# A change to a kernel

A Trainium2 kernel in raw Bass. Each change is traced through the code before it is run; then its result is given, and at the end why.

## The inputs

From the reference program:

~~~python
D_MODEL = 1024
BATCH = 1
SEQ = 512
DEPTH = 1
MEM_LEN = 256
RET_HEADS = 4
RET_HEAD_DIM = 128
RET_WIDTH = RET_HEADS * RET_HEAD_DIM
DIFF_HEADS = 4
DIFF_HALF_DIM = 64
DIFF_V_DIM = 2 * DIFF_HALF_DIM
DIFF_WIDTH = DIFF_HEADS * DIFF_V_DIM
MIX_WIDTH = RET_WIDTH + DIFF_WIDTH
IN_COLS = 4 * RET_WIDTH + 3 * DIFF_WIDTH
MEM_HEADS = 4
MEM_HEAD_DIM = D_MODEL // MEM_HEADS
D_FF = 2816
CHUNK = 128
Q_BLOCK = 128
EPS = 1e-6
NEG_BIG = -1e30
NEG_INF = -1e30
BIG = 1e30
NSA_HEADS = 16
NSA_GROUPS = 4
NSA_HPG = NSA_HEADS // NSA_GROUPS
NSA_DH = 64
NSA_SCALE = NSA_DH ** -0.5
CMP_BLOCK = 32
CMP_STRIDE = 16
CMP_HIDDEN = 128
SEL_BLOCK = 64
SEL_TOPK = 16
N_LOCAL_FORCED = 2
WINDOW = 512
SEL_QBLOCK = 32
WIN_QBLOCK = 128
ML_HEADS = 4
ML_DH = 128
ML_CHUNK = 64
CONV_WIDTH = 4
MEM_DH = 128
MEM_SCALE = MEM_DH ** -0.5
D_FF_2 = -(-8 * D_MODEL // (3 * 256)) * 256
N_BRANCH = 3
NSA_Q = NSA_HEADS * NSA_DH
NSA_KV = NSA_GROUPS * NSA_DH
ML_W = ML_HEADS * ML_DH
def setup_inputs(seed=0):
    out = dict(first_inputs(seed))
    for name, value in second_inputs(seed + 1).items():
        if name != "x":
            out[name + "_2"] = value
    return out
def setup_inputs(seed=0):
    import zlib
    import numpy as np
    out = dict(_drawn_inputs(seed))
    spreads = {}
    factors = {'norm_ffn1': 3.304,
     'ret_norm': 5.545,
     'diff_q_norm': 4.184,
     'diff_k_norm': 4.155,
     'diff_norm': 3.497,
     'norm_mem_q': 8.0,
     'norm_mem_kv': 8.0,
     'mem_q_norm': 8.0,
     'mem_k_norm': 8.0,
     'norm_ffn2': 6.054,
     'cmp_pe_k_2': 64.0,
     'ml_conv_b_2': 28.545,
     'g_mem_2': 5.377,
     'cmp_w1_k_2': 5.018,
     'cmp_w2_k_2': 5.064,
     'cmp_pe_v_2': 8.0,
     'ml_head_g_2': 8.0}
    for name, (base, spread) in spreads.items():
        noise = np.random.default_rng([zlib.crc32(name.encode()), seed]).standard_normal(out[name].shape)
        drawn = base * np.exp(spread * noise) if base else spread * noise
        out[name] = __import__('jax').numpy.asarray(drawn.astype(out[name].dtype))
    for name, factor in factors.items():
        out[name] = (out[name] * factor).astype(out[name].dtype)
    return out
~~~

## The kernel

This version passes the check below. Parts that the changes do not touch are left out, as marked.

~~~python
from contextlib import ExitStack, contextmanager
import numpy as np
import concourse.bass as bass
from concourse import mybir
F32 = mybir.dt.float32
F32R = mybir.dt.float32r
ACT = mybir.ActivationFunctionType
ALU = mybir.AluOpType
AX = mybir.AxisListType
P = 128
D = 1024
T = 512
M = 256
KD = D // P
TT = T // P
MT = M // P
FF = 2816
KF = FF // P
# ... lines 19 to 21 left out
CMP_L, CMP_S, CMP_N = 32, 16, 31
GATE_COLS = 56
GROUPS = 4
# ... lines 25 to 28 left out
EARLY = ((6, (0, 1)), (4, (2, 3)), (1, ()))
# ... lines 30 to 55 left out
LONGER = (KD, 3 * KD)
# ... lines 57 to 70 left out
KV1 = dict(products=16, splits=16, highs=16, pieces=2, free0=2, free1=2, free2=2, free3=2, free4=1, free5=1, free6=1, free7=2, sqs=1, rcp=1, rinv=1,
           turned=1, dve=2)
MEMA = dict(products=16, splits=16, highs=16, free0=4, free1=4, free2=4, free4=4, free5=4, free6=8, free7=4, stats=4,
            spreads=4, sqs=4, rcp=4, rinv=4, normed=4, scores=8, negmax=8, dve=20, probs=8, turned=8, outs=8, hhis=KD,
            hlos=KD, plows=3, xs=8, squares=KD, sums=KD - 1, cleared=1)
# ... lines 76 to 89 stand in the diff
ML_NORM = dict(sqs=4, stats=4, rcp=4, rinv=4, spreads=4, cats=4)
KV2 = dict(products=8, free2=1, free6=1, free4=1, free5=1)
MEM2 = dict(products=4, splits=4, highs=4, free0=2, free1=2, scores=8, free4=4, free5=4, negmax=8, dve=16, probs=8,
# ... lines 93 to 113 left out
    def at(self, name, more=0):
        value = self.base.get(name, 0) + more
        if self.turn is not None and self.events.get(name, 0):
            value = self.turn * self.events[name] + value
        return value
# ... lines 119 to 131 left out
def build(nc, xT, memT, mem2T, par, con, tab, headtab, w8, w7, w4, gatew, cmpw1, cmpw2, outT):
    with ExitStack() as ctx:
        def sb(name, *shape):
            return ctx.enter_context(nc.sbuf_tensor(name, [P, *shape], F32))
        def sbr(name, *shape):
            return ctx.enter_context(nc.sbuf_tensor(name, [P, *shape], F32R))
        def sem(name):
            return ctx.enter_context(nc.semaphore(name))
        bank = [ctx.enter_context(nc.psum_tensor(f"bank{b}", [P, 512], F32)) for b in range(8)]
        x = sb("x", KD, T)
        hhi, hlo = sbr("hhi", KD, T), sbr("hlo", KD, T)
        def twofold(name, *shape):
            with nc.sbuf_tensor(name + "_r", [P, *shape], F32R) as rounded:
                pass
            return sb(name, *shape), rounded
        hid, hid_r = twofold("hid", KF, T)
        with nc.sbuf_tensor("bigr", [P, KD, T], F32R) as bigr:
# ... lines 149 to 155 left out
        consts = sb("consts", K_BASE)
        tables, tables_r = twofold("tables", NTAB)
        gate_w = sb("gate_w", KD, GATE_COLS)
        w2 = sb("w2", P + 64)
# ... lines 160 to 166 stand in the diff
        PT, PT_r = twofold("PT", TT, T)
        sc = sb("sc", 2, T)
        ex = sb("ex", 3, T)
        lanes = sb("lanes", 64)
# ... lines 171 to 176 left out
        big8 = big[:, :].rearrange("p (k t) -> p k t", k=KD)
# ... lines 178 to 183 left out
        sqh = silu[:, 1:3, :]
        PTc = o_sb[:, 1, :]
        exs = [ex[:, 0, :], ex[:, 1, :], ex[:, 2, :], o_sb[:, 0, :]]
        w1k, w1v = w1c[:, 0:CMP_L // 2, :], w1c[:, CMP_L // 2:CMP_L, :]
# ... lines 188 to 194 stand in the diff
        vb_all = hid[:, 16:18, :].rearrange("p a (b c) -> p (a b) c", c=2 * P)
        rows = hid[:, 18:22, :]
        PTr = hid[:, 8:12, :]
# ... lines 198 to 232 left out
        lprod = lanes[:, 18:20]
        maxs = lanes[:, 20:22]
# ... lines 235 to 242 stand in the diff
        gain = sb("gain", KD)
        warm = sb("warm", 16)
        least_square = sb("least_square", HEADS, TT)
        sum_square = sb("sum_square", TT)
# ... lines 247 to 256 left out
        twins = sem("key_twins_copied")
        decays = sem("decay_strip_loaded")
        stored = sem("stored")
        free = [sem(f"bank{b}_free") for b in range(8)]
        products = sem("panel_products")
        stats = sem("sums_over_partitions")
        scores = sem("scores_made")
# ... lines 264 to 276 left out
        xs = sem("x_tiles")
        negmaxs = sem("negated_maxima")
# ... lines 279 to 284 stand in the diff
        cats = sem("head_outputs")
        mems = sem("memory_normed")
        pads = sem("padding_zeroed")
        dves = sem("vector_steps")
# ... lines 289 to 297 left out
        highs = sem("panel_high_parts")
        splits = sem("panels_split")
# ... lines 300 to 312 left out
        def _(sp):
            n = Counts()
            panel = {8: 0, 7: 0, 4: 0}
            source = {8: w8, 7: w7, 4: w4}
            before = RING
            for phase, (turns, events, ktiles) in enumerate(STREAM):
                c = slots_used(len(ktiles))
                per = {k: ktiles.count(k) for k in set(ktiles)}
                first = 0
                if events is KV1:
                    for p in range(16):
# ... lines 324 to 326 left out
                        src = w8[first_k:first_k + 12, :, 2 * (p % 4):2 * (p % 4) + 2, :]
                        for h in range(2):
                            part = src[6 * h + w:6 * h + w + 2].rearrange("b p k c -> p b (k c)")
                            dst = slot[p % RING][:, 4 * h:4 * h + 4, :].rearrange("p (b k) c -> p b (k c)", b=2)
                            sp.dma_start(dst, part).then_inc(loaded[p % RING], 16)
# ... lines 332 to 334 left out
                if events is KV2 or events is MEM2:
                    for p in range(events["products"]):
                        sp.wait_ge(products, n.at("products", p + 1 - RING))
                        if events is MEM2:
                            src, dst = w8[panel[8] + 3 * p], slot[p % RING][:, :, :]
                        elif p < 4:
                            src, dst = w8[panel[8] + 36 + 3 * p + 1], slot[p % RING][:, :, :]
                        else:
                            first_v, q = panel[8] + 36 + 2, p - 4
                            src = w8[first_v:first_v + 10:3, :, 2 * q:2 * q + 2, :].rearrange("h p k c -> p h (k c)")
                            dst = slot[p % RING][:, :, :].rearrange("p (h k) c -> p h (k c)", h=HEADS)
                        sp.dma_start(dst, src).then_inc(loaded[p % RING], 16)
# ... lines 347 to 350 left out
                if events is MEMA:
                    for p in range(16):
                        sp.wait_ge(splits, n.at("splits", p + 1 - RING))
                        src = w8[panel[8] + (6 * (p // 2) + 2 + p % 2 if p < 8 else 16 + p)]
                        sp.dma_start(slot[p % RING][:, :, :], src).then_inc(loaded[p % RING], 16)
# ... lines 356 to 359 left out
                if events is ML:
                    for p in range(16):
                        sp.wait_ge(products, n.at("products", p + 1 - RING))
                        dst = slot[p % RING][:, :, :]
                        if 2 <= p < 6:
                            first_v = panel[8] + 2
                            src = w8[first_v:first_v + 13:4, :, 2 * (p - 2):2 * (p - 2) + 2, :].rearrange("h p k c -> p h (k c)")
                            dst = dst.rearrange("p (h k) c -> p h (k c)", h=HEADS)
                        else:
                            c = p if p < 2 else p - 4
                            src = w8[panel[8] + 4 * (c // 3) + (0, 1, 3)[c % 3]]
                        sp.dma_start(dst, src).then_inc(loaded[p % RING], 16)
# ... lines 372 to 375 left out
                if events is NSA:
                    for p in range(16):
                        sp.wait_ge(products, n.at("products", p + 1 - RING))
                        dst = slot[p % RING][:, :, :]
                        if 3 <= p < 7:
                            first_v = panel[8] + 3
                            src = w8[first_v:first_v + 13:4, :, 2 * (p - 3):2 * (p - 3) + 2, :].rearrange("h p k c -> p h (k c)")
# ... lines 383 to 389 stand in the diff
                    n.past(events)
                    continue
                if events is MIX:
                    at = panel[8]
                    for p in range(36):
                        sp.wait_ge(products, n.at("products", p + 1 - RING))
                        dst, i, d = slot[p % RING][:, :, :], (p - 8) // 5, (p - 8) % 5
                        if p < 8:
                            step = 4 if p < 4 else 3
                            first_v = at + 2 + (0 if p < 4 else 16)
                            src = w8[first_v:first_v + 3 * step + 1:step, :, 2 * (p % 4):2 * (p % 4) + 2, :]
                            src = src.rearrange("h p k c -> p h (k c)")
                            dst = dst.rearrange("p (h k) c -> p h (k c)", h=HEADS)
                        elif p < 28:
                            src = w8[at + (16 + 3 * i + d if d < 2 else 4 * i + (0, 1, 3)[d - 2])]
                        else:
                            src = w8[at + p]
                        sp.dma_start(dst, src).then_inc(loaded[p % RING], 16)
# ... lines 408 to 411 left out
                if phase == 0:
                    for j in range(c):
                        sp.dma_start(slot[j][:, 0:8, :], w8[j]).then_inc(loaded[j], 16)
                    n.past(events)
                    panel[8] += c
                    first = 1
                with n.turns(sp, turns - first, events) as i:
                    for j, k in enumerate(ktiles):
# ... lines 420 to 422 left out
                        src = source[k][bass.ds(at, 1)].rearrange("a p k c -> p (a k) c")
                        sp.dma_start(slot[s][:, 0:k, :], src).then_inc(loaded[s], 16)
# ... lines 425 to 434 left out
        def _(pool):
# ... lines 436 to 440 left out
            def add_square(k, parity, width=T):
                pool.wait_ge(squares, n.at("squares", k + 1))
                pool.wait_ge(sums, n.at("sums", k))
                pool.tensor_tensor(ssum[:, 0:width], ssum[:, 0:width], sq[:, parity, 0:width],
                                   ALU.add).then_inc(sums, 1)
# ... lines 446 to 450 left out
            def split(nth, j, product=None, kt=KD, load=1, halves=False, pieces=1, pair=None):
# ... lines 452 to 456 left out
                if product != "act":
                    pool.tensor_tensor(high, w, nought.unsqueeze(2).to_broadcast([P, KD, P]), ALU.add).then_inc(highs, 1)
                pool.wait_ge(highs, n.at("highs", nth + 1))
                if halves:
                    pool.tensor_tensor(low[:, 0:4, :], w[:, 0:4, :], high[:, 0:4, :].bitcast(F32),
                                       ALU.subtract).then_inc(longer, 1)
                    w, high, low = w[:, 4:kt, :], high[:, 4:kt, :], low[:, 4:kt, :]
                step = kt // pieces
# ... lines 465 to 469 left out
                pool.tensor_tensor(low, w, high.bitcast(F32), ALU.subtract).then_inc(splits, 1)
# ... lines 471 to 596 left out
        def _(pe):
            n = Counts()
            def panel(j, out, moving, stationary_tokens=False, k0=0, ks_=KD, start=True, stop=True, load=1):
# ... lines 600 to 642 left out
            def emptied(b, more=0):
                pe.wait_ge(free[b], n.at(f"free{b}", more))
# ... lines 645 to 683 left out
                    tile_columns(k, events.get("free3", 0))
# ... lines 685 to 1314 left out
            def sparse_panel(c, a, b, ahead={}):
                p, out = c if c < 3 else c + 4, bank[c % 2][:, :]
                high, low = (parts[p % 2][:, part, :, :] for part in range(2))
                if a == 0:
                    pe.wait_ge(splits, n.at("splits", ahead.get("splits", 0) + p + 1))
# ... lines 1320 to 1332 left out
            pe.wait_ge(shifted, 16 * 2 * (GROUPS + 1))
# ... lines 1334 to 1342 left out
            pe.matmul(bank[3][:, 0:GROUPS * CMP_N], w2[:, 0:P], hidk, start=True, stop=True).then_inc(stats, 1)
# ... lines 1344 to 1351 left out
            def next_panel(c, a, b):
                out, (high, low) = bank[c][:, :], (parts[c][:, part, :, :] for part in range(2))
                if a == 0:
                    pe.wait_ge(splits, n.at("splits", NSA["splits"] + c + 1))
# ... lines 1356 to 1362 left out
            def sparse_values(q, a, b):
                high, low = (parts[(3 + q) % 2][:, part, :, :] for part in range(2))
                if a == 0:
                    pe.wait_ge(splits, n.at("splits", 3 + q + 1))
                for m in range(a, b):
# ... lines 1368 to 1374 stand in the diff
                                   start=(q == 0 and m < 16 and m % 4 == 0), stop=(q == 3 and m >= 16 and j == 1))
                if b == 24:
                    mm.then_inc(products, 1)
            def woven(first, count, piece):
                while count:
                    p, a = divmod(first, 24)
                    b = min(24, a + count)
# ... lines 1382 to 1397 stand in the diff
                emptied(2, 1 + 2 * g)
                for t in range(TT):
                    mm = pe.transpose(bank[2][:, t * P:(t + 1) * P], ssum[:, t * P:(t + 1) * P], ident)
                mm.then_inc(cturned, 1)
            def sparse_scores(s):
                g, pair, br, row = s // 16, s // 8 % 2, s // 4 % 2, s % 4
# ... lines 1404 to 1413 stand in the diff
                    emptied((6, 3)[odd], s)
                    for b in range(s % 4 + 1):
                        mm = pe.transpose(bank[(6, 3)[odd]][:, b * P:(b + 1) * P],
                                          exs[(2 * s + odd) % 4][:, b * P:(b + 1) * P], ident)
                    mm.then_inc(turned, 1)
            def sparse_out(c):
                g, pair, br = c // 4, c // 2 % 2, c % 2
                out = bank[(7, 2)[pair]]
                emptied(6, 4 * c + 4)
# ... lines 1423 to 1429 stand in the diff
                for j in range(TT):
                    for odd in range(2):
                        mm = pe.matmul(out[64 * odd:64 * odd + 64, j * P:T],
                                       v_sparse[:, j, g * P + 64 * br:g * P + 64 * br + 64], PTs[odd][:, j, j * P:T],
# ... lines 1434 to 1438 left out
            sparse_panel(2, 12, 24)
            woven(0, 20, sparse_values)
# ... lines 1441 to 1447 stand in the diff
                    if g == GROUPS - 1 and s < STEPS:
                        woven(3 * p + 2 * nth, 2 - nth, next_panel)
                    elif s < 5:
                        woven(values_done, fill[nth], sparse_values)
# ... lines 1452 to 1455 left out
                    if nth == 0:
                        if s >= 6 and s % 4 == 2:
                            sparse_out((s - 6) // 4)
                        if 2 <= s < STEPS + 2:
# ... lines 1460 to 1466 stand in the diff
            pe.wait_ge(acts, n.at("acts"))
            def gated_panel(c, a, b):
                p, out = c if c < 2 else c + 4, bank[c % 2][:, :]
                high, low = (parts[p % 2][:, part, :, :] for part in range(2))
# ... lines 1471 to 1498 left out
            def gated_scores(i, j):
# ... lines 1500 to 1502 left out
                pe.matmul(bank[4 + j % 2][:, 0:T - j * P], ks[:, i % 2, j * P:(j + 1) * P], qs[:, i % 2, j * P:T],
                          start=True, stop=True).then_inc(scores, 1)
# ... lines 1505 to 1527 left out
            for i in range(HEADS):
                o, nq, nk = 3 * i + 2, 3 * i + 3, 3 * i + 4
                last = i == HEADS - 1
# ... lines 1531 to 1665 left out
        def _(act):
# ... lines 1667 to 1702 left out
            def copy(out, source, b, scale=1.0):
                act.activation(out, source, ACT.Copy, scale=scale).then_inc(free[b], 1)
# ... lines 1705 to 1747 left out
            def ffn_up():
# ... lines 1749 to 1757 left out
                for part in EARLY:
                    last = part == EARLY[-1]
# ... lines 1760 to 2024 left out
            def query_tile(h, c):
# ... lines 2026 to 2030 left out
                made = act.activation(sqh[:, c, :], made_in, ACT.Square)
# ... lines 2032 to 2034 left out
            def memory_exponentials(h, pair):
                act.wait_ge(negmaxs, n.at("negmax", 2 * h + pair + 1))
                for s in range(2):
                    a = 2 * pair + s
                    made = act.activation(exm[a][:, 0:M], bank[4 + pair][:, s * M:(s + 1) * M], ACT.Exp,
# ... lines 2040 to 2052 left out
            for h in range(HEADS):
                last = h == HEADS - 1
# ... lines 2055 to 2070 left out
                if last:
                    for p in (10, 11):
                        act.wait_ge(loaded[p % RING], 16 * n.at(f"loads{p % RING}", 1 + p // RING))
                        act.activation(cross_parts[p][:, 0, :, :], slot[p % RING][:, :, :], ACT.Copy).then_inc(highs, 1)
# ... lines 2075 to 2083 left out
            for c in range(2):
                act.wait_ge(outs, n.at("outs", 7 + c))
                act.activation(cross_high[:, 6 + c, :], bank[(7, 2)[c]][:, :], ACT.Copy).then_inc(hhis, 1)
# ... lines 2087 to 2100 left out
            for rows_to in range(2):
                half = slice(64 * rows_to, 64 * rows_to + 64)
                act.dma_start(w1k[half, :, :], cmpw1[0:64, rows_to:CMP_L:2, :]).then_inc(cmp_loaded, 16)
                act.dma_start(w1v[half, :, :], cmpw1[64:P, 1 - rows_to:CMP_L:2, :]).then_inc(cmp_loaded, 16)
# ... lines 2105 to 2109 left out
            for k in range(KD):
                act.wait_ge(h32s, n.at("h32s", k + 1))
                act.activation(hhi[:, k, :], h32[:, k, :], ACT.Copy).then_inc(hhis, 1)
# ... lines 2113 to 2142 left out
            act.wait_ge(free[2], n.at("free2", 1))
            act.activation(lf[:, 3, :, :], ifp[:, :, 4:8], ACT.Abs).then_inc(acts, 1)
            act.wait_ge(acts, 2)
            act.activation(lf[:, 3, :, :], lf[:, 3, :, :], ACT.Exp, scale=-1.0).then_inc(acts, 1)
# ... lines 2147 to 2150 left out
            shifted_copies(GROUPS)
            place_group(2)
            act.wait_ge(free[3], n.at("free3", 2))
# ... lines 2154 to 2159 stand in the diff
            act.wait_ge(acts, n.at("acts", 1))
            act.activation(hidk, bank[3][:, 0:all_n], ACT.Silu, bias=pebias[:, 0:1]).then_inc(free[3], 1)
            act.wait_ge(turned, n.at("turned", 1))
            act.activation(pebias[:, 1:2], bank[6][:, bias_at:bias_at + 1], ACT.Copy).then_inc(acts, 1)
            act.wait_ge(acts, n.at("acts", 2))
            act.wait_ge(dves, n.at("dve", 1))
            for a in range(4):
                mm = act.activation(hidv[:, :, a, 0:CMP_N], bank[6][:, 0:all_n].rearrange("p (g b) -> p g b", g=GROUPS),
# ... lines 2168 to 2190 stand in the diff
                    act.wait_ge(turned, n.at("turned", 2 * s + odd + 1))
                    b = (6, 3)[odd]
                    copy(PTs[odd][:, 0:row + 1, row * P:(row + 1) * P],
                         bank[b][:, 0:(row + 1) * P].rearrange("p (a b) -> p a b", a=row + 1), b)
            def sparse_exponentials(s):
                for odd in range(2):
                    b, k, width = 4 + odd, (2 * s + odd) % 4, (s % 4 + 1) * P
                    act.wait_ge(free[b], n.at(f"free{b}", s + 1))
                    act.activation(exs[k][:, 0:width], scs[k][:, 0:width], ACT.Exp, bias=least[:, k:k + 1], scale=-1.0,
                                   accum_out=esum[:, k:k + 1]).then_inc(exps, 1)
# ... lines 2201 to 2211 stand in the diff
                    act.wait_ge(products, n.at("products", 7))
                    for t, b in enumerate((0, 1, 2, 7)):
                        copy(v_sparse[:, t, :], bank[b][:, :], b)
# ... lines 2215 to 2235 stand in the diff
                act.wait_ge(products, n.at("products", (nth if nth < 2 else nth + 4) + 1))
                if i >= 1:
                    act.wait_ge(dves, n.at("dve", 12 * i - 12 + (8, 12)[c]))
                copy(xp[:, c, 3:T + 3], bank[nth % 2][:, :], nth % 2)
            def conv_silu(i, c):
                act.wait_ge(dves, n.at("dve", 12 * i + (8, 12)[c]))
                at = C_HEAD + C_HEADN * i + 8 + c
                act.activation((qs, ks)[c][:, i % 2, :], o_sb[:, c, :], ACT.Silu, bias=params[:, at:at + 1]).then_inc(convs, 1)
            def gate_exponentials(i):
                for j in range(TT):
                    act.wait_ge(dves, n.at("dve", 12 * i + j + 1))
                    act.activation(gate_decay[:, j, 0:T - j * P], gate_decay[:, j, 0:T - j * P], ACT.Exp,
                                   scale=-1.0).then_inc(exps, 1)
# ... lines 2249 to 2252 left out
            def gated_squares(i):
                act.wait_ge(outs, n.at("outs", i + 1))
                act.activation(var[:, :], bank[7][:, :], ACT.Square)
                act.activation(sum_square[:, :], bank[3][:, 0:TT], ACT.Square, scale=EPS ** 0.5).then_inc(sqs, 1)
# ... lines 2257 to 2276 left out
            for i in range(HEADS):
                last = i == HEADS - 1
# ... lines 2279 to 2303 left out
            def merge_high(q, product, load=1):
# ... lines 2305 to 2307 left out
                act.activation(merge_parts[q][:, 0, 0:kt, :], slot[q][:, 0:kt, :], ACT.Copy).then_inc(highs, 1)
            def branch_high(k):
                act.activation(cat_high[k], hid[:, k, :], ACT.Copy).then_inc(hhis, 1)
            for h in range(HEADS):
                memory_exponentials(h, 0)
                memory_exponentials(h, 1)
                if h == HEADS - 1:
                    act.wait_ge(cats, n.at("cats"))
                    act.wait_ge(free[2], n.at("free2"))
                    act.wait_ge(free[7], n.at("free7"))
                    act.wait_ge(scores, n.at("scores", 2 * HEADS))
# ... lines 2319 to 2380 left out
        def _(dve):
# ... lines 2382 to 2418 left out
            def ffn_up(loads=None):
# ... lines 2420 to 2425 left out
                for turns, early in EARLY:
                    first = loads and not done
# ... lines 2428 to 2447 left out
            def norm_memory(g):
                reciprocal_mean(0, 0, 1.0 / D, EPS, M)
                for k in range(KD):
                    last = scaled(memh[:, k, :], memh[:, k, :], params[:, g + k:g + k + 1], M)
# ... lines 2452 to 2543 left out
            def step(instruction):
                instruction.then_inc(dves, 1)
                done[0] += 1
                return done[0]
# ... lines 2548 to 2680 left out
            def memory_probs(h, pair):
# ... lines 2682 to 2685 left out
                for a in (2 * pair, 2 * pair + 1):
                    made = dve.tensor_scalar(exm[a][:, 0:M], exm[a][:, 0:M], rsm[:, a:a + 1], None, ALU.mult)
                made.then_inc(probs, 1)
            for h in range(HEADS):
# ... lines 2690 to 2697 left out
                for c in range(2):
                    dve.wait_ge(free[c], n.at(f"free{c}", h + 1))
                    q = (qs, ks)[h % 2][:, c, :]
                    made = dve.tensor_tensor(q, q, bank[3][:, :], ALU.mult)
                made.then_inc(normed, 1)
# ... lines 2703 to 2706 left out
            for c in range(2):
                dve.wait_ge(hhis, n.at("hhis", 7 + c))
                b = (7, 2)[c]
                dve.tensor_tensor(cross_low[:, 6 + c, :], bank[b][:, :], cross_high[:, 6 + c, :].bitcast(F32),
                                  ALU.subtract).then_inc(free[b], 1)
            for m in range(KD):
                dve.wait_ge(products, n.at("products", 8 + m + 1))
                dve.tensor_tensor(x[:, m, :], bank[cross_bank[m]][:, :], x[:, m, :], ALU.add).then_inc(xs, 1)
# ... lines 2715 to 2727 left out
            dve.wait_ge(free[3], n.at("free3", 1))
            for k in range(KD + 2):
                if k < KD:
                    scaled(h32[:, k, :], x[:, k, :], gain[:, k:k + 1]).then_inc(h32s, 1)
                if k >= 2:
                    dve.wait_ge(hhis, n.at("hhis", k - 1))
                    dve.tensor_tensor(hlo[:, k - 2, :], h32[:, k - 2, :], hhi[:, k - 2, :].bitcast(F32),
                                      ALU.subtract).then_inc(hlos, 1)
            dve.wait_ge(free[3], n.at("free3", 2))
# ... lines 2737 to 2744 left out
            dve.tensor_tensor(ifp[:, :, :], g4[:, :, 48:56],
                              params[:, C_GATEB:C_GATEB + 8].unsqueeze(1).to_broadcast([P, TT, 8]),
                              ALU.add).then_inc(free[2], 1)
            dve.wait_ge(free[2], n.at("free2", 1))
# ... lines 2749 to 2754 left out
            dve.tensor_tensor(lf[:, 1, :, :], lf[:, 0, :, :], lf[:, 3, :, :], ALU.subtract).then_inc(dves, 1)
            dve.tensor_tensor(lf[:, 2, :, :], lf[:, 3, :, :], lf[:, 0, :, :], ALU.subtract).then_inc(dves, 1)
# ... lines 2757 to 2763 left out
            dve.tensor_tensor(rows[0:4, 2, :], bank[3][0:4, :], rows[0:4, 1, :], ALU.add).then_inc(free[3], 1)
            dve.wait_ge(stats, n.at("stats", 2))
            dve.tensor_copy(acol[:, :, :], bank[3][:, 0:16].rearrange("p (t h) -> p h t", t=TT))
            dve.tensor_copy(least_square[:, :, :], bank[3][:, 16:32].rearrange("p (t h) -> p h t", t=TT)).then_inc(free[3], 1)
# ... lines 2768 to 2775 stand in the diff
                rows_a, at = slice(32 * a, 32 * a + 32), a // 2 * P + 64 * (a % 2)
# ... lines 2777 to 2792 stand in the diff
                dve.tensor_tensor(c16, c16, cmx.unsqueeze(2).to_broadcast([P, 16, CMP_N]), ALU.subtract).then_inc(cmps, 1)
            def compressed_back(g):
                mul = tables[:, K_CMUL:K_CMUL + TT * CMP_N].rearrange("p (t n) -> p t n", t=TT)
                e4 = rinv[:, :].rearrange("p (t a n) -> p t a n", t=TT, a=4)[:, :, :, 0:CMP_N]
# ... lines 2797 to 2800 left out
            def compressed_division(g):
# ... lines 2802 to 2808 left out
                dve.tensor_tensor(pc16, e16, csum.unsqueeze(2).to_broadcast([P, 16, CMP_N]), ALU.mult).then_inc(cprobs, 1)
            def sparse_minima(s):
                width = (s % 4 + 1) * P
                for odd in range(2):
                    b, k = 4 + odd, (2 * s + odd) % 4
                    dve.wait_ge(scores, n.at("scores", 2 * s + odd + 1))
                    dve.tensor_tensor_reduce(scs[k][:, 0:width], bank[b][:, 0:width],
                                             tables[:, K_CAUS + T - width:K_CAUS + T], 1.0, 3e38,
                                             ALU.add, ALU.min, least[:, k:k + 1]).then_inc(free[b], 1)
            def sparse_probs(s):
                g, pair, br, row, a = s // 16, s // 8 % 2, s // 4 % 2, s % 4, 2 * s % 4
                dve.wait_ge(exps, n.at("exps", 2 * s + 2))
                made = step(dve.reciprocal(rsm[:, a:a + 2], esum[:, a:a + 2]))
                dve.wait_ge(dves, n.at("dve", made))
                for odd in range(2):
                    e, gate = exs[a + odd][:, 0:(row + 1) * P], 12 * g + 3 * (2 * pair + odd) + 1 + br
# ... lines 2825 to 2846 stand in the diff
            done[0] = 0
            def conv(i, c):
# ... lines 2849 to 2852 left out
                for tap in range(4):
                    at = C_HEAD + C_HEADN * i + 4 * c + tap
                    w = params[:, at:at + 1]
                    if tap == 0:
                        made = step(dve.tensor_scalar(y, xp[:, c, 0:T], w, None, ALU.mult))
                    else:
                        dve.wait_ge(dves, n.at("dve", made))
                        made = step(dve.scalar_tensor_tensor(y, xp[:, c, tap:tap + T], w, y, ALU.mult, ALU.add))
# ... lines 2861 to 2868 left out
            def gated_probs(i, j):
                b, w = 4 + j % 2, T - j * P
                dve.wait_ge(exps, n.at("exps", 4 * i + j + 1))
                dve.wait_ge(scores, n.at("scores", 4 * i + j + 1))
# ... lines 2873 to 2897 left out
            for i in range(HEADS):
                last = i == HEADS - 1
# ... lines 2900 to 2923 left out
            for k in range(16):
                dve.wait_ge(hhis, n.at("hhis", k + 1))
                dve.tensor_tensor(cat_low[k], hid[:, k, :], cat_high[k].bitcast(F32), ALU.subtract).then_inc(hlos, 1)
# ... lines 2927 to 2994 left out
def kernel(**inputs):
# ... lines 2996 to 3006 left out
    w8, w7, w4 = [], [], []
# ... lines 3008 to 3033 left out
    w8.extend(_panels(_np, win, [two(kv(0, g), kv(1, g)) for g in range(GROUPS)]))
# ... lines 3035 to 3090 left out
~~~

## The check

Each version is built for the chip and then run in the instruction-level simulator with its race detector on. The run must end, and the outputs must be finite and agree with the reference within bounds. A version can fail by a data race, a semaphore race, a deadlock, NaN or inf, wrong values, a read of memory that it has not written, or a refusal by the build. The simulator fills memory that was never written with NaN and refuses most reads of bytes that still belong to an earlier tile. The race detector takes semaphore waits and drains, with what follows from them, as order. Queue order serves between TensorE's matmuls and transposes, except in the row-tile case below; on another engine it does not order a compute instruction's write after an earlier compute instruction's read, whatever the distance. It also counts as data races, when nothing orders them, two engines on one PSUM bank and 32-partition quadrant, reads included; two matmuls from different row tiles of one tiling mode into one bank and quadrant; and two Pool instructions in which different Q7 cores both read or both write the same 16 partitions, the cores being counted from each operand's start partition. A wait on an engine's compute instruction covers its earlier compute instructions. Most reads of SBUF or PSUM bytes last written under another tensor's name are refused, padding included.

## Change 1, to the kernel above

~~~diff
--- before.py
+++ after.py
@@ -76,14 +76,24 @@
 CMP = dict(products=4, splits=4, highs=4, free0=2, free1=2, dve=1, acts=2, stats=2, free3=2, turned=2, free6=2)
 STEPS = 16 * GROUPS
 QUARTERS = STEPS // 4
-NSA = dict(products=16, splits=16, highs=16, free0=7, free1=7, free2=9, free3=STEPS, free4=STEPS,
+NSA = dict(products=16, splits=16, highs=16, free0=8, free1=10, free2=9, qkhighs=3 * GROUPS, free3=STEPS, free4=STEPS,
            free5=STEPS, free6=STEPS, free7=1 + 2 * GROUPS, twins=GROUPS, cscores=GROUPS, cmps=GROUPS, cexps=GROUPS,
            cprobs=GROUPS, cturned=GROUPS, scores=2 * STEPS, exps=2 * STEPS, probs=2 * STEPS, turned=2 * STEPS, outs=8,
-           dve=5 * GROUPS + STEPS)
-FILL = [(6, 0)] + [(3, 2 + (p < 2)) for p in range(12)] + [(4, 0)]
-V_FILL = [(8, 8)] * 4 + [(12, 0), (0, 0)] + [(5, 4)] * 8
+           dve=7 * GROUPS + STEPS)
+FILL = [(6, 0)] + [(3, 3)] * 6 + [(3, 2)] * 6
+V_FILL = [(8, 8)] * 4 + [(12, 0), (0, 0)] + [(6, 5)] * 6 + [(6, 0)]
+FREED = (0, 0, 1, 3, 3, 4, 4, 6, 5, 7, 7, 8)
+CBANK, CFREED = (1, 1, 0, 1), (1, 5, 6, 9)
 def earlier(c):
-    return c // 2 if c < 3 else (c + 1) // 2 + (c + 1) % 2
+    return FREED[c]
+def woven_records(s):
+    g, p = s // 16, s % 16
+    return V_FILL[p] if g == 0 and p < len(V_FILL) else FILL[p] if 0 < g < GROUPS - 1 and p < len(FILL) else (0, 0)
+def panels_finished(s):
+    made = 3 * 24 + sum(sum(woven_records(a)) for a in range(5, s))
+    return range(made // 24, (made + sum(woven_records(s))) // 24) if s >= 5 else range(0)
+def key_or_pair(c):
+    return (0, 1, None)[c] if c < 3 else (None, 0, 1)[c % 3]
 GATES = dict(outs=1, free7=1, gates=1, acts=5, free2=1, dve=4, stats=2, free3=2, turned=1, free6=1)
 ML = dict(products=16, splits=16, highs=16, free0=6, free1=6, free4=9, free5=9, free6=1, free7=5, mspreads=4,
           dve=48, exps=16, convs=8, scores=16, outs=4)
@@ -160,7 +170,7 @@
         ssum = sb("ssum", T)
         var, var_r = twofold("var", T)
         rinv = sb("rinv", T)
-        silu = sb("silu", 3, T)
+        silu, silu_r = twofold("silu", 3, T)
         qs, qs_r = twofold("qs", 2, T)
         ks, ks_r = twofold("ks", 2, T)
         vs, vs_r = twofold("vs", T)
@@ -188,7 +198,8 @@
         keys2, values2 = (hid[:, a:a + GROUPS + 1, :].rearrange("p g (r a) -> p g r a", r=CMP_S) for a in (0, 8))
         PTs = (PT, hid[:, 8:12, :])
         scs = (sc[:, 0, :], sc[:, 1, :], hid[:, 12, :], hid[:, 13, :])
-        kc_all = hid[:, 15, 0:GROUPS * 64].rearrange("p (g a b) -> p g a b", g=GROUPS, a=2)[:, :, :, 0:CMP_N]
+        kc_both = hid_r[:, 15, 0:GROUPS * 64].rearrange("p (g a) -> p g a", g=GROUPS)
+        kc_parts = kc_both.rearrange("p g (a b) -> p g a b", a=2)[:, :, :, 0:CMP_N]
         hidk = hid[:, 13, 0:GROUPS * CMP_N]
         hidv = hid[:, 14, :].rearrange("p (g a b) -> p g a b", g=GROUPS, a=4)
         gate_rows = hid[0:GATE_COLS, 17, :]
@@ -235,8 +246,9 @@
         nought = lanes[:, 53:54]
         least = lanes[:, 56:60]
         cmx, csum = lanes[:, 24:40], hp[:, 0:16]
-        q_of = (qs, big8[:, 4:6, :], qs, big8[:, 4:6, :])
-        k_of = (ks, big8[:, 6:8, :], ks, big8[:, 6:8, :])
+        q_heads = ((qs_r[:, 0, :], qs_r[:, 1, :], vs_r[:, :], hid_r[:, 6, :]),
+                   (silu_r[:, 2, :], hid_r[:, 14, :], hid_r[:, 21, :], hid_r[:, 7, :]))
+        k_parts = ((ks_r, silu_r[:, 0:2, :]), (bigr[:, 4:6, :], bigr[:, 6:8, :]))
         v_sparse = big8[:, 0:TT, :]
         c16, e16, pc16 = (t[:, :].rearrange("p (a n) -> p a n", n=32)[:, :, 0:CMP_N] for t in (var, rinv, ssum))
         gsum, gsq = vs, silu[:, 0:2, :]
@@ -279,6 +291,8 @@
         probs = sem("probabilities")
         cmps = sem("shifted_compressed_scores")
         cscores = sem("compressed_scores")
+        qkhighs = sem("query_or_key_high_parts")
+        kc_highs = sem("compressed_key_high_parts")
         cexps = sem("compressed_exponentials")
         cprobs = sem("compressed_probabilities")
         cturned = sem("compressed_turned")
@@ -383,7 +397,7 @@
                             dst = dst.rearrange("p (h k) c -> p h (k c)", h=GROUPS)
                         else:
                             c = p if p < 3 else p - 4
-                            src = w8[panel[8] + 4 * (c // 3) + c % 3]
+                            src = w8[panel[8] + 4 * (c // 3) + (c if c < 3 else (c - 1) % 3)]
                         sp.dma_start(dst, src).then_inc(loaded[p % RING], 16)
                     panel[8] += 16
                     before = RING
@@ -1368,7 +1382,7 @@
                     t, j = (m // 4, m // 2 % 2) if m < 16 else ((m - 16) // 2, m % 2)
                     at = (0, 1, 2, 7)[t]
                     if q == 0 and m < 16 and m % 4 == 0:
-                        emptied(at, (2, 1, 0, 1)[t])
+                        emptied(at, (2, 2, 0, 1)[t])
                     out = bank[at][:, :].rearrange("p (h c) -> p h c", h=GROUPS)
                     mm = pe.matmul(out, (hhi if m < 16 else hlo)[:, 2 * q + j, t * P:(t + 1) * P],
                                    (low if m < 16 and m % 2 else high)[:, j::2, :],
@@ -1382,16 +1396,17 @@
                     piece(p, a, b)
                     first, count = first + b - a, count - (b - a)
             def compressed_scores(g):
-                for odd in range(2):
-                    emptied((3 * g + odd) % 2, earlier(3 * g + odd) + 1)
+                for c in (3 * g, 3 * g + 1) if g == 0 else (3 * g + 1, 3 * g + 2):
+                    emptied(c % 2, earlier(c) + 1)
+                emptied(CBANK[g], CFREED[g])
                 emptied(7, 1 + 2 * g if g else 0)
                 if g == 0:
                     emptied(3)
                 for t in range(TT):
-                    for pair in range(2):
-                        at = (2 * t + pair) * 64
-                        out = bank[7][:, at:at + 64].rearrange("p (a b) -> p a b", a=2)[:, :, 0:CMP_N]
-                        mm = pe.matmul(out, q_of[g][:, pair, t * P:(t + 1) * P], kc_all[:, g, :, :], start=True, stop=True)
+                    for a in range(4):
+                        at = (t % 2 * 4 + a) * 64
+                        mm = pe.matmul(bank[7 if t < 2 else CBANK[g]][:, at:at + 64], q_heads[g % 2][a][:, t * P:(t + 1) * P],
+                                       kc_both[:, g, :], start=True, stop=True)
                 mm.then_inc(cscores, 1)
             def turn_compressed(g):
                 pe.wait_ge(cprobs, n.at("cprobs", g + 1))
@@ -1404,10 +1419,12 @@
                 if s % 16 == 0:
                     pe.wait_ge(twins, 32 * n.at("twins", g + 1))
                 for odd in range(2):
-                    half = slice(64 * odd, 64 * odd + 64)
                     emptied(4 + odd, s)
-                    pe.matmul(bank[4 + odd][:, 0:(row + 1) * P], q_of[g][half, pair, row * P:(row + 1) * P],
-                              k_of[g][half, br, 0:(row + 1) * P], start=True, stop=True).then_inc(scores, 1)
+                    for part in range(2):
+                        mm = pe.matmul(bank[4 + odd][:, 0:(row + 1) * P],
+                                       q_heads[g % 2][2 * pair + odd][:, row * P:(row + 1) * P],
+                                       k_parts[g % 2][br][:, part, 0:(row + 1) * P], start=(part == 0), stop=(part == 1))
+                    mm.then_inc(scores, 1)
             def turn_sparse(s):
                 pe.wait_ge(probs, n.at("probs", 2 * s + 2))
                 for odd in range(2):
@@ -1423,7 +1440,7 @@
                 emptied(3, 4 * c + 4)
                 if br == 0:
                     for b in range(2):
-                        emptied(b, (3, 2)[b])
+                        emptied(b, 3)
                     emptied(2, 2 + 2 * g)
                     emptied(7, 2 + 2 * g)
                     pe.matmul(out[:, :], vb_all[:, g, pair * P:(pair + 1) * P], PTc, start=True, stop=True)
@@ -1441,7 +1458,7 @@
             panels_done, values_done = 3 * 24, 20
             for s in range(STEPS + 3):
                 g, p = s // 16, s % 16
-                fill = V_FILL[p] if g == 0 and p < len(V_FILL) else FILL[p] if 0 < g < GROUPS - 1 and p < len(FILL) else (0, 0)
+                fill = woven_records(s)
                 if s < STEPS:
                     sparse_scores(s)
                 for nth in range(2):
@@ -1460,7 +1477,7 @@
                             turn_sparse(s - 2)
                 if p == (4 if g else 5) and s < STEPS:
                     turn_compressed(g)
-                if p == 12 and g < GROUPS - 1:
+                if p == 13 and g < GROUPS - 1:
                     compressed_scores(g + 1)
             n.past(NSA)
             pe.wait_ge(dves, n.at("dve"))
@@ -2154,6 +2171,17 @@
             act.activation(least_square[:, :, :], least_square[:, :, :], ACT.Exp, scale=-2.0).then_inc(acts, 1)
             n.past(GATES)
             place_group(3)
+            def query_or_key(c, ahead=0):
+                g, p, pair, b = c // 3, c if c < 3 else c + 4, key_or_pair(c), c % 2
+                act.wait_ge(products, n.at("products", ahead + p + 1))
+                for odd in range(2):
+                    half = slice(64 * odd, 64 * odd + 64)
+                    if pair is None:
+                        mm = act.activation(k_parts[g % 2][odd][half, 0, :], bank[b][half, :], ACT.Copy, scale=-1.0)
+                    else:
+                        mm = act.activation(q_heads[g % 2][2 * pair + odd][half, :], bank[b][half, :], ACT.Copy, scale=64 ** -0.5)
+                mm.then_inc(qkhighs, 1)
+            query_or_key(0, CMP["products"])
             all_n, bias_at = GROUPS * CMP_N, GROUPS * CMP_N
             act.wait_ge(stats, n.at("stats", 1))
             act.activation(pebias[:, 0:1], bank[3][:, bias_at:bias_at + 1], ACT.Copy).then_inc(acts, 1)
@@ -2168,23 +2196,14 @@
                                     ACT.Silu, bias=pebias[:, 1:2])
             mm.then_inc(free[6], 1)
             act.wait_ge(stats, n.at("stats", 2))
-            for odd in range(2):
-                half = slice(64 * odd, 64 * odd + 64)
-                placed = act.activation(kc_all[half, :, odd, :], bank[3][half, 0:all_n].rearrange("p (g b) -> p g b", g=GROUPS), ACT.Copy)
-            placed.then_inc(free[3], 1)
+            act.activation(kc_parts[:, :, 0, :], bank[3][:, 0:all_n].rearrange("p (g b) -> p g b", g=GROUPS),
+                           ACT.Copy).then_inc(kc_highs, 1)
             n.past(CMP)
-            def query_or_key(c):
-                g, p = c // 3, c if c < 3 else c + 4
-                act.wait_ge(products, n.at("products", p + 1))
-                if c % 3 < 2:
-                    copy(q_of[g][:, c % 3, :], bank[c % 2][:, :], c % 2, 64 ** -0.5)
-                    return
-                k, b = k_of[g], c % 2
-                act.activation(k[0:64, 0, :], bank[b][0:64, :], ACT.Copy, scale=-1.0)
-                copy(k[64:P, 1, :], bank[b][64:P, :], b, -1.0)
+            def key_twins(c):
+                b, (first, second) = c % 2, k_parts[c // 3 % 2]
                 act.wait_ge(free[b], n.at(f"free{b}", earlier(c) + 1))
-                act.dma_start(k[64:P, 0, :], k[0:64, 0, :]).then_inc(twins, 16)
-                act.dma_start(k[0:64, 1, :], k[64:P, 1, :]).then_inc(twins, 16)
+                act.dma_start(first[64:P, :, :].bitcast(F32), first[0:64, :, :].bitcast(F32)).then_inc(twins, 16)
+                act.dma_start(second[0:64, :, :].bitcast(F32), second[64:P, :, :].bitcast(F32)).then_inc(twins, 16)
             def place_sparse(s):
                 row = s % 4
                 for odd in range(2):
@@ -2201,11 +2220,10 @@
             def compressed_exponentials(g):
                 act.wait_ge(cmps, n.at("cmps", g + 1))
                 act.activation(e16, c16, ACT.Exp).then_inc(cexps, 1)
-            query_or_key(0)
             query_or_key(1)
             compressed_exponentials(0)
             query_or_key(2)
-            panels_made = 3 * 24
+            key_twins(2)
             for s in range(STEPS + 3):
                 g, p = s // 16, s % 16
                 if s == 5:
@@ -2215,21 +2233,21 @@
                 if p == (5 if g else 6) and s < STEPS:
                     act.wait_ge(cturned, n.at("cturned", g + 1))
                     copy(PTc, bank[2][:, :], 2)
+                for c in panels_finished(s - 2):
+                    if key_or_pair(c) is None:
+                        key_twins(c)
                 if 2 <= s < STEPS + 2:
                     place_sparse(s - 2)
                 if s < STEPS:
                     sparse_exponentials(s)
-                if p == 15 and g < GROUPS - 1:
-                    compressed_exponentials(g + 1)
+                if p == 0 and 0 < g < GROUPS:
+                    compressed_exponentials(g)
                 if s >= 10 and s % 8 == 3 or s == STEPS + 2:
                     c = (s - 8) // 8
                     act.wait_ge(outs, n.at("outs", c + 1))
                     copy(hid[:, c, :], bank[(7, 2)[c % 2]][:, :], (7, 2)[c % 2])
-                fill = V_FILL[p] if g == 0 and p < len(V_FILL) else FILL[p] if 0 < g < GROUPS - 1 and p < len(FILL) else (0, 0)
-                if s >= 5:
-                    for c in range(panels_made // 24, (panels_made + sum(fill)) // 24):
-                        query_or_key(c)
-                    panels_made += sum(fill)
+                for c in panels_finished(s):
+                    query_or_key(c)
             n.past(NSA)
             def conv_input(i, c):
                 nth = 3 * i + c
@@ -2768,8 +2786,21 @@
             n.past(GATES)
             dve.wait_ge(gates_made, 1)
             dve.memset(vb_all, 0.0)
-            dve.memset(hid[:, 15, 0:GROUPS * 64], 0.0)
+            dve.memset(kc_both.bitcast(F32), 0.0)
             dve.memset(hidv, 0.0).then_inc(dves, 1)
+            def query_low(c):
+                g, pair, b = c // 3, key_or_pair(c), c % 2
+                dve.wait_ge(qkhighs, n.at("qkhighs", c + 1))
+                for odd in range(2):
+                    half, other = slice(64 * odd, 64 * odd + 64), slice(64 * (1 - odd), 64 * (1 - odd) + 64)
+                    if pair is None:
+                        high, low, scale = k_parts[g % 2][odd][half, 0, :], k_parts[g % 2][odd][half, 1, :], -1.0
+                    else:
+                        head, scale = q_heads[g % 2][2 * pair + odd], 64 ** -0.5
+                        high, low = head[half, :], head[other, :]
+                    last = dve.scalar_tensor_tensor(low, bank[b][half, :], scale, high.bitcast(F32), ALU.mult, ALU.subtract)
+                last.then_inc(free[b], 1)
+            query_low(0)
             dve.wait_ge(dves, n.at("dve", 1))
             dve.wait_ge(turned, n.at("turned", 2))
             for a in range(4):
@@ -2777,16 +2808,26 @@
                 last = dve.tensor_copy(vb_all[rows_a, :, at:at + 64],
                                        bank[6][rows_a, 0:GROUPS * 64].rearrange("p (g b) -> p g b", g=GROUPS))
             last.then_inc(free[6], 1)
+            dve.wait_ge(kc_highs, 1)
+            dve.tensor_tensor(kc_parts[:, :, 1, :], bank[3][:, 0:GROUPS * CMP_N].rearrange("p (g b) -> p g b", g=GROUPS),
+                              kc_parts[:, :, 0, :].bitcast(F32), ALU.subtract).then_inc(free[3], 1)
             n.past(CMP)
             done[0] = 0
             def compressed_front(g):
                 c4 = var[:, :].rearrange("p (t a n) -> p t a n", t=TT, a=4)
                 add = tables[:, K_CADD:K_CADD + TT * CMP_N].rearrange("p (t n) -> p t n", t=TT)
                 dve.wait_ge(cscores, n.at("cscores", g + 1))
-                dve.tensor_tensor(c4[:, :, :, 0:CMP_N],
-                                  bank[7][:, :].rearrange("p (t a n) -> p t a n", t=TT, a=4)[:, :, :, 0:CMP_N],
-                                  add.unsqueeze(2).to_broadcast([P, TT, 4, CMP_N]), ALU.add).then_inc(free[7], 1)
+                halves = [(b, c4[:, t:t + 2, :, 0:CMP_N], add[:, t:t + 2, :],
+                           bank[b][:, :].rearrange("p (t a w n) -> p t a w n", t=2, a=4, w=2)[:, :, :, :, 0:CMP_N])
+                          for t, b in ((0, 7), (2, CBANK[g]))]
+                for b, c, mask, s_parts in halves:
+                    s = step(dve.tensor_tensor(c, s_parts[:, :, :, 0, :], mask.unsqueeze(2).to_broadcast([P, 2, 4, CMP_N]),
+                                               ALU.add))
+                dve.wait_ge(dves, n.at("dve", s))
+                for b, c, mask, s_parts in halves:
+                    dve.tensor_tensor(c, s_parts[:, :, :, 1, :], c, ALU.add).then_inc(free[b], 1)
                 dve.wait_ge(free[7], n.at("free7", 2 * g + 2 if g else 1))
+                dve.wait_ge(free[CBANK[g]], n.at(f"free{CBANK[g]}", CFREED[g] + 1))
             def compressed_maxima():
                 s = step(dve.tensor_reduce(cmx, c16, AX.X, ALU.max))
                 dve.wait_ge(dves, n.at("dve", s))
@@ -2825,22 +2866,26 @@
                     dve.tensor_scalar(e, e, rsm[:, a + odd:a + odd + 1], gates[:, row, gate:gate + 1], ALU.mult,
                                       ALU.mult).then_inc(probs, 1)
             dve.wait_ge(zeros_set, 1)
+            query_low(1)
             compressed_front(0)
             compressed_maxima()
+            query_low(2)
             compressed_back(0)
             compressed_division(0)
             for s in range(STEPS + 1):
                 if s < STEPS:
                     sparse_minima(s)
+                for c in panels_finished(s - 1):
+                    query_low(c)
                 if s >= 1:
                     sparse_probs(s - 1)
-                if s < STEPS - 16 and s % 16 == 13:
+                if s < STEPS - 16 and s % 16 == 14:
                     compressed_front(s // 16 + 1)
-                if s < STEPS - 16 and s % 16 == 14:
+                if s < STEPS - 16 and s % 16 == 15:
                     compressed_maxima()
-                if 16 <= s < STEPS and s % 16 == 0:
+                if 16 <= s < STEPS and s % 16 == 1:
                     compressed_back(s // 16)
-                if 16 <= s < STEPS and s % 16 == 1:
+                if 16 <= s < STEPS and s % 16 == 2:
                     compressed_division(s // 16)
             assert done[0] == NSA["dve"], done
             n.past(NSA)
~~~

### Trace

1. The hunks, in order.
- Constants: `NSA` gets free0=8, free1=10, qkhighs=12, dve=7·4+64; new `FILL`, `V_FILL`, `FREED`, `CBANK`, `CFREED`, helper functions.
- `silu` gains an F32R twin `silu_r`.
- `kc_both`, `kc_parts`: F32R views of `hid` row 15.
- `q_heads` (`qs_r`, `vs_r`, `hid_r` 6; `silu_r` 2, `hid_r` 14, 21, 7) and `k_parts` (`ks_r`, `silu_r` 0:2; `bigr` 4:8).
- Semaphores `qkhighs`, `kc_highs`.
- SP: from panel 3 on, the key panel comes first in a group.
- PE: `emptied(1, 2)` before the values; `compressed_scores` over bank 7 and `CBANK[g]`; `sparse_scores` in two parts; `emptied(1, 3)`; compressed scores at p == 13.
- ACT: `query_or_key` writes high parts, `query_or_key(0)` moved into CMP; `kc_highs`; `key_twins` DMAs.
- DVE: memset of `kc_both`; `query_low`; low part of `kc`; `compressed_front` on two banks; step schedule shifted by one.

2. Fill sums. The first five `V_FILL` entries give 64+12 = 76, and 20+76 = 96 = 4·24 value records. Entries 6 to 12 give 66+6 = 72. `FILL` gives 6+36+30 = 72. Each group completes three panels: c=3 at s=8 (72+33 = 105), c=4 at s=10 (127), c=5 at s=12 (144); c=6 at s=19 (168), c=7 at s=24 (195), c=8 at s=28 (216); c=9, 10, 11 at s=35, 40, 44.

3. DVE count. `compressed_front` adds two `step` calls per group: 5+2 = 7, so the assertion on `done[0]` holds.

4. free0 and free1 in NSA, in time order.
- Bank 0: c0→1, c2→2, value copy→3, c4→4, c6→5, c8→6, `compressed_front(2)`→7, c10→8. Total 8.
- Bank 1: c1→1, `compressed_front(0)`→2, value copy→3, c3→4, c5→5, `compressed_front(1)`→6, c7→7, c9→8, c11→9, `compressed_front(3)`→10. Total 10.
- `FREED`: c2 1, c4 3, c6 4, c8 5, c10 7; c3 3, c5 4, c7 6, c9 7, c11 8. All match, as do `CFREED` (1, 5, 6, 9) and the value waits (2, 2).

5. Does an early increment disturb a CMP count? `query_low(0)` runs before `n.past(CMP)` and raises free0 to CMP's 2 plus 1. ACT waits products ≥ CMP's 4 + 1 first, and the PE's write of panel 0 needs `earlier(0)` = 0 more, so CMP's two frees come before it. `qkhighs` appears only in `NSA`, so `n.at("qkhighs", 1)` is 1. The PE's CMP lines 1320 to 1351 are mostly left out; `sparse_panel(c, a, b, ahead={})` already carries an `ahead` offset.

6. Is there a cycle in the steady loop? At s=8 the PE finishes c=3; ACT runs `query_or_key(3)` at the end of its s=8; DVE runs `query_low(3)` at s=9 after `sparse_minima(9)`, which needs `sparse_scores(9)`, issued before step 9's fill. `key_twins(3)` at ACT s=10 waits free1 ≥ 4, given by then. `compressed_scores(1)` at PE s=13 waits free1 ≥ 5 from `query_low(5)` at DVE s=13, which needs only scores(13) and ACT's end of s=12. `compressed_exponentials(1)` at ACT s=16 follows `sparse_exponentials(16)` and needs `compressed_maxima` at DVE s=15. Panel 7 starts at PE s=20, after `compressed_front(1)` at s=14. No cycle arises.

7. Bank access by two engines. `query_low` reads `bank[b]` after `qkhighs`, which sits on ACT's last read. Bank 3 is read by DVE after `kc_highs`, and free3 moves to that read, CMP count still 2. In `compressed_front` the second pair waits `dves` at `s`, ordering the rewrite of `c`.

8. Reuse across groups. c=6 overwrites `ks_r` and `silu_r[0:2]` at s≈19, after products from a matmul later in the PE queue than group 0's scores; the Trainium skill, "PSUM — Partial Sum Buffer", states that matmuls complete in program order. The twins DMA of group 0 is covered by the PE's `twins` wait at s=0. `hid_r` 6 and 7 are last read by scores of groups 2 and 3; ACT's `copy(hid[:, 6])` comes at s=59 and row 7 at s=66, both behind `outs`. Row 6 belongs to even groups, last read at s=47; row 7 at s=63. Both close. `hid_r` 14 overlays `hidv` and is first written at s=12, long after CMP.

9. `query_or_key(0)` moved into CMP writes `qs_r[0:64,0]`, `qs_r[64:128,1]`. Whether `qs`, `vs` or `silu` hold live data then (`w1c`, `hidk` sources) rests on left-out lines.

10. Two SBUF inputs. `query_low` has one PSUM input and one SBUF input on the same `half`; the output starts on the other half, 64 partitions from 0 or 64. One PSUM input is legal. On output in another half for 64 partitions the Trainium skill does not say.

11. Names of bytes. `q_heads` are written by ACT and DVE under the `_r` names on both halves, each of `k_parts` on one half; the twins DMAs use `first[...].bitcast(F32)`, the same tensor on both sides, no cast. The PE reads them under the same names.

12. `kc_both`: does every column read have a writer under `hid_r`? The matmul now reads `kc_both[:, g, :]`, 64 columns, including padding columns 31 and 63. `dve.memset(kc_both.bitcast(F32), 0.0)` writes all 256 columns under `hid_r`. The memset precedes `dve.memset(hidv, 0.0).then_inc(dves, 1)`, and ACT waits `dves` ≥ 1 before its `kc_parts` write; a wait covers earlier instructions. DVE itself waits `dves` ≥ 1 before writing the low part. The PE's `emptied(3)` at g=0 covers the low write. Ordered. The remaining doubt is operand legality: the padding reaching an F32R matmul is produced by an F32-typed memset, and the key halves by F32-typed DMAs. On a rounding check for float32r producers the Trainium skill does not say.

13. Values. Head layout: rows `half` hold high, rows `other` hold low; the key has both halves equal after twins. Two parts give (qh+ql)·(kh+kl). Compressed keys were previously placed per half from bank 3, so both halves hold the same key; the high and low columns are summed in `compressed_front`. Column order `(t a w n)` equals `at = (t % 2 * 4 + a) * 64`. The old head order a = 2·pair+odd is kept. SP: c=3 gives index 2 (key), c=4 index 0, c=5 index 1, matching `key_or_pair`. Each compressed matmul has `start=True` on disjoint columns with no accumulation.

14. DVE write after read on `var`: `compressed_front(g+1)` rewrites `c16` read by ACT's exponentials of group g, which `compressed_back(g)` consumed earlier; its waits are in left-out lines and unchanged.

15. Later reads under plain names: `silu`, `vs`, `qs` and `hid` 14, 21 now last hold `_r` writes. The printed ML lines write `qs`, `ks` before use. `rows = hid[:, 18:22]` row 3 is row 21, overwritten at s=12 by `q_heads[1][2]`; the printed GATES lines write only `rows[0:4, 2]`, and any ML reader of row 3 is left out. `gate_rows` is row 17, `vb_all` rows 16 and 17 as before.

16. Weighing. Counts, waits and layouts all agree and no printed line shows a fault. The riskiest new access is the PE's read of `kc_both[:, g, :]` with padding, closed by the memset under `hid_r` and `emptied(3)`. Residual risks, in order: a build refusal over F32-typed producers of F32R operands, then an overlay clash on row 21 or `silu`. The forecast is a pass.

Verdict before the run: it passes the check (chance of passing: 62 in 100).

### Result

The version passed the check. It also gave the right result on a Trainium2 chip.

## Why change 1 passed

A near version read memory that it had not written, or went out of bounds:

~~~text
RuntimeError: Attempt to read data for sbuf tensor hid_r (id: 9) accessed memory that's potentially conflicting with
  - hid (line 145, 
~~~

From that version to this one:

~~~diff
--- before.py
+++ after.py
@@ -2787,5 +2787,5 @@
             dve.wait_ge(gates_made, 1)
             dve.memset(vb_all, 0.0)
-            dve.memset(hid[:, 15, 0:GROUPS * 64], 0.0)
+            dve.memset(kc_both.bitcast(F32), 0.0)
             dve.memset(hidv, 0.0).then_inc(dves, 1)
             def query_low(c):
~~~

The most fragile place is the padding of the compressed keys. Before the change the PE read `kc_all[:, g, :, :]`, cut to `0:CMP_N`. It now reads `kc_both[:, g, :]`: 64 columns per group, under the name `hid_r`.

ACT writes `kc_parts[:, :, 0, :]` and DVE writes `kc_parts[:, :, 1, :]`, 31 columns each. Columns 31 and 63 of each group are left, 8 of the 256 columns, and their last writer before the PE's read is the memset.

The deciding rule comes from the check: most reads of SBUF or PSUM bytes last written under another tensor's name are refused, padding included. The near version kept `dve.memset(hid[:, 15, 0:GROUPS * 64], 0.0)`, which zeroes the same bytes under `hid`. Its message names a read of `hid_r` conflicting with `hid`. It names no instruction, so the reader is likely the first matmul of `compressed_scores(0)`.

`dve.memset(kc_both.bitcast(F32), 0.0)` writes those bytes under `hid_r`. ACT's wait on `dves` orders it before the high part. `emptied(3)` at `g == 0` puts the PE read after DVE's low write, and so after the memset. The old line was safe in the original kernel because `kc_all` was a view of `hid`.

Both memsets store the same zeros, and `compressed_front` drops the padding with `0:CMP_N`, so the near version would likely be harmless on a chip (not run).

The trace in hindsight. Step 12 decided it: padding columns 31 and 63, closed by the memset under `hid_r` and `emptied(3)`.

Two false details. Step 2 gives 195 records for c=7 at s=24; the count is 186 + 5 + 5 = 196, and s=24 stands. In step 8: "`hid_r` 14 ... is first written at s=12". Row 14 is `q_heads[1][1]`, written by c=4 at s=10; s=12 is c=5, rows 21 and 7. The conclusion stands.

Step 10 is too wide: the output of `query_low` starts on the other half only for query panels; for key panels `low` is on the same `half`. Steps 5, 9, 14 and 15 rested on left-out lines.

The pass settles that the build accepts this F32-typed memset and these F32-typed twins DMAs feeding F32R operands (step 12) and the other-half output (step 10). It also settles that the overlays on `silu` and row 21 raise no refused read. The chip run gave right values for these inputs.

To carry over. When a change moves a read to an aliased twin tensor such as `hid_r`, or widens it over padding columns, list every byte read and check that its last writer, the zeroing memset included, uses the same tensor name.
